# A change to a kernel

A Trainium2 kernel in raw Bass. Each change is traced through the code before it is run; then its result is given, and at the end why.

## The inputs

From the reference program:

~~~python
D_MODEL = 1024
BATCH = 1
SEQ = 256
DEPTH = 1
D_MIX = D_MODEL
D_CONV = D_MIX // 2
CONV_GROUPS = 8
D_GLA = D_MIX - D_CONV
GLA_HEADS = 4
HEAD_V = D_GLA // GLA_HEADS
HEAD_K = HEAD_V // 2
D_GLA_K = GLA_HEADS * HEAD_K
GATE_RANK = 16
GATE_NORMALIZER = 16.0
CHUNK = 64
D_FF = 2816
CONV_WIDTH = 3
EPS = 1e-6
SPLIT_SIZES = (D_CONV, D_CONV, D_CONV,
               D_GLA_K, D_GLA_K, D_GLA, D_GLA,
               GATE_RANK, GATE_RANK)
D_IN = sum(SPLIT_SIZES)
DEPTH_2 = 2
HEAD_DIM = 64
N_HEADS_TOTAL = D_MODEL // HEAD_DIM
N_HEADS_FOX = N_HEADS_TOTAL // 2
N_HEADS_SB = N_HEADS_TOTAL - N_HEADS_FOX
N_HEADS_SWA = N_HEADS_TOTAL
N_KV_SWA = max(1, N_HEADS_SWA // 8)
WINDOW = 128
Q_BLOCK = 128
ROPE_THETA = 500000.0
ROPE_DIM = HEAD_DIM // 4
D_FF_2 = ((8 * D_MODEL // 3 + 127) // 128) * 128
N_EXPERTS = 8
TOP_K = 2
D_FF_EXPERT = 7 * D_MODEL // 2
D_PLE = 256
LN_EPS = 1e-5
N_EVEN = (DEPTH_2 + 1) // 2
N_ODD = DEPTH_2 // 2
DEEPNORM_ALPHA = (2.0 * DEPTH_2) ** 0.25
def setup_inputs(seed=0):
    out = dict(first_inputs(seed))
    for name, value in second_inputs(seed + 1).items():
        if name != "x":
            out[name + "_2"] = value
    return out
def setup_inputs(seed=0):
    import zlib
    import numpy as np
    out = dict(_drawn_inputs(seed))
    spreads = {}
    factors = {'gate_bias_fwd': 3.655, 'gate_bias_bwd': 3.135, 'c_sinks_2': 7.821, 'router_b_2': 6.476}
    for name, (base, spread) in spreads.items():
        noise = np.random.default_rng([zlib.crc32(name.encode()), seed]).standard_normal(out[name].shape)
        drawn = base * np.exp(spread * noise) if base else spread * noise
        out[name] = jnp.asarray(drawn.astype(out[name].dtype))
    for name, factor in factors.items():
        out[name] = (out[name] * factor).astype(out[name].dtype)
    return out
~~~

## The kernel

This version passes the check below. Parts that the changes do not touch are left out, as marked.

~~~python
from contextlib import ExitStack
import concourse.bass as bass
from concourse import mybir
ALU = mybir.AluOpType
ACT = mybir.ActivationFunctionType
F32 = mybir.dt.float32
F32R = mybir.dt.float32r
I32 = mybir.dt.int32
BF16 = mybir.dt.bfloat16
U32 = mybir.dt.uint32
AX_X = mybir.AxisListType.X
P = 128
SEQ, D = 256, 1024
NT = SEQ // P
KD = D // P
NB = 512
# ... lines 17 to 19 left out
GLA_HEADS, HEAD_K, HEAD_V, GLA_CHUNK, RANK = 4, 64, 128, 64, 16
N_GK = GLA_HEADS * HEAD_K
C_GB, C_GC, C_GV, C_Q, C_K, C_V, C_GO, C_LR = 0, 512, 1024, 1536, 1792, 2048, 2560, 3072
# ... lines 23 to 48 left out
def weight_plan(w):
    def wide(m, k, n0, n):
        step = min(k, CHUNK // n) if n < NB else CHUNK // NB
        return (n0, n, [(k0, min(step, k - k0), m) for k0 in range(0, k, step)])
    def project(m, k, n):
        return [wide(m, k, n0, min(NB, n - n0)) for n0 in range(0, n, NB)]
    def gated(m):
        out = []
        for n0 in range(0, D_FF, NB):
            n = min(NB, D_FF - n0)
            out += [wide(m, KD, n0, n), wide(m, KD, D_FF + n0, n)]
        return out
    def ple(i):
        return [wide(w["ple_proj"][i], D_PLE // P, n0, NB) for n0 in range(0, D, NB)] + \
            [wide(w["ple_gate"][i], KD, n0, NB) for n0 in range(0, D, NB)]
# ... lines 64 to 73 left out
MOE_PAIRS = D_EXP // NB
# ... lines 75 to 77 left out
def build(nc, a, out, upto="end"):
# ... lines 79 to 98 left out
    LOOPS = {"w_in": (3, 2 * NB), "w_up": (5, NB), "ffn_up": (5, NB)}
    with ExitStack() as ctx:
# ... lines 101 to 135 left out
        busy = ones_tri[:].bitcast(BF16)
# ... lines 137 to 142 left out
        head_gain = sb("head_gain", [P, HEAD_V])
# ... lines 144 to 153 left out
        (p0, logd, tmp0, cum, e1, e2, e3, qk0, conv_w, gate_w, dec, ss8) = layout(
            at_phase, ("p0", [P, NT, D_IN], F32), ("logd", [P, NT, NB], F32), ("tmp0", [P, NT, NB], F32),
# ... lines 156 to 159 left out
        (kout, st, lrt) = layout(
            o_logd, ("kout", [P, NT, NB], F32),
            ("st", [P, 2, 2, 2 * NT, P], F32),
            ("lrt", [2 * RANK + 1, SEQ], F32))
        (state, q_half) = layout(
            at_xt, ("state", [P, 4, 4, HEAD_V], F32), ("q_half", [P, 2, 4, SEQ], F32))
# ... lines 166 to 185 left out
        (busy_first,) = layout(at_phase, ("busy_first", [P, NB], BF16))
        (sig, p_out) = layout(at_phase, ("sig", [P, 2, NT, NB], F32), ("p_out", [P, NT, D], F32))
        (xn_hi, xn_lo, xg_hi, xg_lo, mh_hi, mh_lo, mg, mh, rw, rw_hi, rw_lo) = layout(
            at_phase, ("xn_hi", [P, NT, D], F32R), ("xn_lo", [P, NT, D], F32R), ("xg_hi", [P, KD, P], F32R),
            ("xg_lo", [P, KD, P], F32R), ("mh_hi", [P, KE, P], F32R), ("mh_lo", [P, KE, P], F32R),
            ("mg", [P, NB], F32), ("mh", [P, 2, NB], F32), ("rw", [P, KD, N_EXP], F32), ("rw_hi", [P, KD, N_EXP], F32R),
# ... lines 192 to 196 left out
        psum = ctx.enter_context(nc.psum_tensor("psum", [P, 8, NB], F32))
        acc = [[psum[:, 2 * s + t, :] for t in range(NT)] for s in range(2)]
        scr = psum[:, 4:8, :]
        def sb_bank(g, u):
            return psum[:, 4 + 2 * (g % SB_SETS) + u, :]
        def sb_banks(g):
            b_ = 4 + 2 * (g % SB_SETS)
            return psum[:, b_:b_ + 2, 0:SCW]
        def acc_t(s, c_):
            return psum[:, 2 * s + c_ // 2, (c_ % 2) * SEQ:(c_ % 2 + 1) * SEQ]
        def acc_tall(s, nc_):
            return psum[:, 2 * s:2 * s + -(-nc_ // 2), :].rearrange("p b (f n) -> p (b f) n", n=SEQ)
        N_BEFORE_MOE = chunk0.get("moe", N_STATIC)
        R_ITEM = MOE_CHUNKS // RING
        def item_width(k):
            down = MOE_UP_CHUNKS <= k < MOE_CHUNKS
            return NB * MOE_DOWN[(k - MOE_UP_CHUNKS) % len(MOE_DOWN)] if down else CHUNK
# ... lines 214 to 245 left out
        def _(sp):
# ... lines 247 to 261 left out
            if "moe" in live:
                def expert(e, r):
                    k = N_BEFORE_MOE
                    for j in range(MOE_PAIRS):
                        for n0 in (j * NB, D_EXP + j * NB):
                            for k0 in (0, 4):
                                load(k, r, moe_up[bass.ds(e, 1), k0 * P:(k0 + 4) * P, n0:n0 + NB]
                                     .rearrange("e (k p) n -> p (e k) n", p=P), 4, NB)
                                k += 1
                    for n0 in (0, NB):
                        k0 = 0
                        for nk in MOE_DOWN:
                            load(k, r, moe_down[bass.ds(e, 1), k0 * P:(k0 + nk) * P, n0:n0 + NB]
                                 .rearrange("e (k p) n -> p (e k) n", p=P), nk, NB)
# ... lines 276 to 287 left out
            for q in range(2):
                sp.wait_ge(S("ple_added"), 3 + q)
                sp.dma_start(out[0, :, q * NB:(q + 1) * NB].rearrange("(t p) n -> p t n", p=P), x[:, :, q * NB:(q + 1) * NB])\
# ... lines 291 to 300 left out
        def _(pool):
# ... lines 302 to 320 left out
            pool.dma_start(head_gain[:], a["gla_head_norm"].broadcast_to([P, HEAD_V])).then_inc(S("head_gain_landed"), 16)
# ... lines 322 to 344 left out
            gc, gv = p0[:, :, C_GC:C_GC + D_HALF], p0[:, :, C_GV:C_GV + D_HALF]
# ... lines 346 to 359 left out
            pool.tensor_tensor(ya, ya, p0[:, :, C_GB:C_GB + D_HALF], ALU.mult).then_inc(S("ya_ready"), 1)
# ... lines 361 to 407 left out
        def _(act):
# ... lines 409 to 444 left out
            def squares(name):
                for bb, cc, n0, n, ps in phase[name]:
                    round_to(cc + len(ps) + 2)
                    wait_used(act, cc + len(ps))
                    for t in range(NT):
                        col = 8 + NT * (n0 // NB) + t
# ... lines 451 to 463 left out
            evacuate("w_lr", p0)
# ... lines 465 to 469 left out
            evacuate("w_in", p0)
# ... lines 471 to 487 left out
            go = p0[:, :, C_GO:C_GO + D_HALF]
# ... lines 489 to 491 left out
            copy(e2[:], psum[:, 0:4, 0:SEQ], ACT.Square).then_inc(S("o_sq"), 1)
# ... lines 493 to 497 left out
            def up_conv(blocks, r):
                (bg, cg, n0, n, _), (bv, cv, _, _, _) = blocks
                j, nc_ = n0 // NB, n // P
# ... lines 501 to 529 left out
            def softmax(q, probs, smx_):
                act.wait_ge(S("at_negm"), q + 1)
                for h in range(8):
                    for t, (c0, c1) in enumerate(((0, P), (P, SCW))):
                        i = copy(probs[:, h, c0:c1], probs[:, h, c0:c1], ACT.Exp, bias=smx_[:, 1, t, h:h + 1],
# ... lines 535 to 562 left out
            def fox_probs(half):
                act.wait_ge(S("fox_negm"), half + 1)
                for h in range(4 * half, 4 * half + 4):
                    for t, (c0, c1) in enumerate(((0, P), (P, SCW))):
                        copy(s_all[:, h, c0:c1], s_all[:, h, c0:c1], ACT.Exp, bias=smx[:, 1, t, h:h + 1],
# ... lines 568 to 603 left out
            def up_gated(blocks, r):
                (bg, cg, n0, n, _), (bv, cv, _, _, _) = blocks
                j, nc_ = n0 // NB, n // P
# ... lines 607 to 670 left out
            def item(i):
                c0, r = N_BEFORE_MOE, i * R_ITEM
                for j in range(MOE_PAIRS):
                    wait_used(act, c0 + 4 * j + 2, r)
                    if j:
                        act.wait_ge(S("mh_ready"), MOE_PAIRS * i + j)
                    copy(mg[:], psum[:, 2 * (j % 2), :], ACT.Silu).then_inc(S("mg_ready"), 1)
                    rounds(4 * j + 4, 4 * j + 6, r)
                    if j:
                        act.wait_ge(S("mh_t"), MOE_PAIRS * i + j)
                        copy(mh_hi[:, 4 * j - 4:4 * j, :], psum[:, 6 + (j - 1) % 2, :].rearrange("p (k n) -> p k n", n=P))\
# ... lines 682 to 685 left out
                copy(mh_hi[:, 4 * j - 4:4 * j, :], psum[:, 6 + (j - 1) % 2, :].rearrange("p (k n) -> p k n", n=P))\
                    .then_inc(S("mh_hi_ready"), 1)
                k = 4 * j + 4
                for n in range(2):
# ... lines 690 to 692 left out
                    wait_used(act, c0 + end, r)
                    copy(ys_hi[:, n * NB:(n + 1) * NB], psum[:, 4 + n, :], scale=gslot[:, 0:1])\
# ... lines 695 to 720 left out
        def _(dve):
# ... lines 722 to 772 left out
            def add_half(h, part):
                cols = slice(h * NB, (h + 1) * NB)
# ... lines 775 to 779 left out
            def follow_add(name):
                for bb, cc, n0, n, ps in phase[name]:
                    round_to(cc + len(ps) + 2)
                    wait_used(dve, cc + len(ps))
                    add_half(n0 // NB, lambda t: acc[bb % 2][t])
# ... lines 785 to 814 left out
            cum_ps = psum[:, 2:4, :].rearrange("p b (f n) -> p (b f) n", n=SEQ)
# ... lines 816 to 833 left out
            dve.memset(st[:], 0.0)
            dve.drain()
            for d, tri in ((0, tri_fwd), (1, tri_bwd)):
                dve.wait_ge(S("gla_scores"), d + 1)
                dve.copy_predicated(st[:, d].rearrange("p a b n -> p (a b) n"),
                                    tri[:].bitcast(I32).unsqueeze(1).broadcast_to([P, 8, P]),
                                    psum[:, 2 * d:2 * d + 2, :].rearrange("p b (k n) -> p (b k) n", n=P))\
# ... lines 841 to 855 left out
            for t in range(NT):
                go = p0[:, t, C_GO:C_GO + D_HALF].rearrange("p (b n) -> p b n", n=HEAD_V)
                TT(go, go, head_gain[:].unsqueeze(1).broadcast_to([P, GLA_HEADS, HEAD_V]), ALU.mult)
            dve.wait_ge(S("o_sq"), 1)
            dve.reduce_sum(ss8[:, 2, :], e2[:].rearrange("p a (b n) -> p (a b) n", n=HEAD_V), AX_X)
            dve.drain()
            TS(ss8[:, 0, :], ss8[:, 2, :], 1.0 / HEAD_V, RMS_EPS, ALU.mult, ALU.add).then_inc(S("o_ms"), 1)
# ... lines 863 to 865 left out
            o8 = e3[:].rearrange("p a (b n) -> p (a b) n", n=HEAD_V)
            for t in range(NT):
                TT(o8[:, 4 * t:4 * t + 4, :].rearrange("p (a b) n -> p a b n", b=2),
                   psum[:, 2 * t:2 * t + 2, 0:SEQ].rearrange("p a (b n) -> p a b n", n=HEAD_V),
                   ss8[:, 2, 4 * t:4 * t + 4].rearrange("p (a b) -> p a b", b=2).unsqueeze(3).broadcast_to([P, 2, 2, HEAD_V]),
# ... lines 871 to 873 left out
            for t in range(NT):
                heads = lambda v: v.rearrange("p (b a n) -> p a b n", a=2, n=HEAD_V)
                TT(heads(y[:, t, D_HALF:D]), o8[:, 4 * t:4 * t + 4, :].rearrange("p (a b) n -> p a b n", b=2),
                   heads(p0[:, t, C_GO:C_GO + D_HALF]), ALU.mult)
# ... lines 878 to 881 left out
            def up_conv(blocks, r):
                (bg, cg, n0, n, _), (bv, cv, _, _, _) = blocks
                j, nc_ = n0 // NB, n // P
# ... lines 885 to 906 left out
            if "w_up" in live:
                rms_before(2, 2)
                dve.wait_ge(S("cw_turned"), 1)
                dve.tensor_copy(cw[:].rearrange("p j k -> p (j k)"), psum[:, 0, 0:3 * 2 * KF]).then_inc(S("cw_ready"), 1)
# ... lines 911 to 929 left out
            def turned_probs(q):
                for h in range(8):
                    dve.wait_ge(S("at_t"), 8 * q + h + 1)
                    dve.tensor_copy(pt2[:, h % 2, :], psum[:, h % 2, 0:SCW]).then_inc(S("at_pt"), 1)
            def attended(q, smx_, column):
# ... lines 935 to 940 left out
                for t in range(NT):
                    i = TT(y[:, t, column:column + 8 * DH].rearrange("p (h n) -> p h n", n=DH),
                           psum[:, 2 + t, :].rearrange("p (h n) -> p h n", n=DH),
# ... lines 944 to 961 left out
            def fox_scores(half):
                hs = slice(4 * half, 4 * half + 4)
                for h in range(4 * half, 4 * half + 4):
                    dve.wait_ge(S("fox_qk"), h + 1)
                    for t, (c0, c1) in enumerate(((0, P), (P, SCW))):
                        i = STT(s_all[:, h, c0:c1], scr[:, h % 4, c0:c1], cq[:, t, h:h + 1], mask_fox[:, c0:c1],
# ... lines 968 to 1038 left out
            def up_gated(blocks, r):
                (bg, cg, n0, n, _), (bv, cv, _, _, _) = blocks
                j, nc_ = n0 // NB, n // P
# ... lines 1042 to 1117 left out
            def take_item(n):
                dve.wait_ge(S("gathered"), 3 * n + 2)
                dve.tensor_copy(xg_lo[:], psum[:, 2:4, :].rearrange("p b (k n) -> p (b k) n", n=P)).then_inc(S("xg_ready"), 1)
            def item(i):
                c0, r = N_BEFORE_MOE, i * R_ITEM
                for j in range(MOE_PAIRS):
# ... lines 1124 to 1127 left out
                    wait_used(dve, c0 + 4 * j + 4, r)
                    if j >= 2:
                        dve.wait_ge(S("mh_t"), MOE_PAIRS * i + j - 1)
                    TT(mh[:, j % 2, :], mg[:], psum[:, 2 * (j % 2) + 1, :], ALU.mult).then_inc(S("mh_ready"), 1)
# ... lines 1132 to 1137 left out
                for n in range(2):
# ... lines 1139 to 1142 left out
                    o = slice(n * NB, (n + 1) * NB)
                    STT(ys_lo[:, o], psum[:, 4 + n, :], gslot[:, 0:1], ys_hi[:, o].bitcast(F32), ALU.mult, ALU.subtract)\
                        .then_inc(S("ys_ready"), 1)
                take_item(i + 1)
                for t in range(NT):
                    dve.wait_ge(S("scattered"), 2 * i + t + 1)
                    TT(y[:, t, :], y[:, t, :], psum[:, 4 * t:4 * t + 2, :].rearrange("p b n -> p (b n)"), ALU.add)\
# ... lines 1150 to 1152 left out
            def lo_h(i, j):
                dve.wait_ge(S("mh_hi_ready"), MOE_PAIRS * i + j + 1)
                TT(mh_lo[:, 4 * j:4 * j + 4, :], psum[:, 6 + j % 2, :].rearrange("p (k n) -> p k n", n=P),
# ... lines 1156 to 1165 left out
            if "moe" in live:
# ... lines 1167 to 1233 left out
                    dve.reduce_sum(eidf[:, k:k + 1], tmp8, AX_X)
                    for src, dst in ((rank1, sc), (comb, cc_)):
                        TT(hot1, src, pick.unsqueeze(1).broadcast_to([P, NT, N_EXP]), ALU.mult)
                        dve.drain()
                        dve.reduce_sum(dst[:, :, N_EXP + k], hot1, AX_X)
                        dve.drain()
                    TS(sc[:, :, N_EXP + k], sc[:, :, N_EXP + k], -1.0 - P, None, ALU.add)
                    dve.drain()
                dve.tensor_copy(route_i[:, 0:3], eidf[:, 0:3])
                dve.drain().then_inc(S("routed"), 1)
                n_items = dve.value_load(route_i[0:1, 3:4], min_val=N_EXP, max_val=ITEMS)
                with dve.Fori(0, ITEMS) as i:
                    with dve.If(i < n_items):
                        item(i)
                    dve.end_ifs()
                me.cap = N_STATIC
                for t in range(NT):
                    for h in range(2):
                        dve.bn_stats(bn[:, t, h, :], y[:, t, h * NB:(h + 1) * NB])
                layer_norm(7, 10, y)
            if "ple1" in live:
                r = n_items * R_ITEM
                me.chunk += RING
                ple(1, 10, r)
        @block.tensor
        def _(pe):
            pe.sem_inc(S("w_used"), RING)
            mm = pe.matmul
            def rows_chunk(bl, i, hi, lo, rc=0, between=None):
                bb, cc, n0, n, ps = bl
                k0, nk, _ = ps[i]
                kmax = ps[-1][0] + ps[-1][1] - 1
                slot = (cc + i) % RING
                pe.wait_ge(S("lo_ready"), RING + cc + i + 1 + RING * rc)
                for kk in range(nk):
                    k = k0 + kk
                    wh = w_hi[:, slot, kk * n:(kk + 1) * n]
                    wl = w_lo[:, slot, kk * n:(kk + 1) * n]
                    for t in range(NT):
                        o = acc[bb % 2][t][:, 0:n]
                        mm(o, hi(k, t), wh, start=(k == 0), stop=False)
                        mm(o, hi(k, t), wl, start=False, stop=False)
                        m = mm(o, lo(k, t), wh, start=False, stop=(k == kmax))
                    if between:
                        between(k)
                m.then_inc(S("w_used"), 1)
            def wait_acc(bb, r=0):
                pe.wait_ge(S(f"acc_free{bb % 2}"), bb // 2 + 1 + r)
            def products(bl, r, hi, lo, r4=None, used=None):
                ra = 0 if r4 is not None else r
                rc = r if r4 is None else r4
                wait_acc(bl[0], ra)
                for i, (k0, _, _) in enumerate(bl[4]):
                    if used:
                        used(k0)
                    rows_chunk(bl, i, hi, lo, rc)
            def cols_chunk(bl, i, r=0):
                bb, cc, n0, n, ps = bl
                k0, nk, _ = ps[i]
                slot = (cc + i) % RING
                pe.wait_ge(S("lo_ready"), RING + cc + i + 1 + RING * r)
                for kk in range(nk):
                    k = k0 + kk
                    for c_ in range(-(-n // P)):
                        w_ = min(P, n - c_ * P)
                        cols = slice(kk * n + c_ * P, kk * n + c_ * P + w_)
                        o = acc_t(bb % 2, c_)[0:w_, :]
                        mm(o, w_hi[:, slot, cols], xt_hi[:, k, :], start=(k == 0 and c_ % 2 == 0), stop=False,
                           skip_group_check=True)
                        mm(o, w_hi[:, slot, cols], xt_lo[:, k, :], start=False, stop=False, skip_group_check=True)
                        m = mm(o, w_lo[:, slot, cols], xt_hi[:, k, :], start=False, stop=(k == KD - 1),
                               skip_group_check=True)
                m.then_inc(S("w_used"), 1)
            def products_t(bl, r):
                wait_acc(bl[0], r)
                for i in range(len(bl[4])):
                    cols_chunk(bl, i, r)
            xh = lambda k, t: xt_hi[:, k, t * P:(t + 1) * P]
            xl = lambda k, t: xt_lo[:, k, t * P:(t + 1) * P]
            hh = lambda k, t: ht_hi[:, k, t * P:(t + 1) * P]
# ... lines 1314 to 1322 stand in the diff
                    pe.wait_ge(S("busy_ready"), 1)
                    keep_warm(BEFORE[m], 7, busy_first)
                    pe.wait_ge(S("ident_ready"), 1)
                else:
                    if m == 1:
                        pe.wait_ge(S("tri_ready"), 1)
                    keep_warm(BEFORE[m])
                for t in range(NT):
                    if t and m:
                        keep_warm(4)
                    pe.wait_ge(S("t_source"), NT * m + t + 1)
                    for g in range(2):
                        for k in range(4):
                            i = turn(scr[:, 2 * t + g, k * P:(k + 1) * P], src[:, t, (4 * g + k) * P:(4 * g + k + 1) * P])
                        i.then_inc(S("t_ready"), 1)
                if m not in (0, 6, 10):
                    keep_warm(7, 3)
                pe.wait_ge(S("xt_ready"), 4 * (m + 1))
            def project(name, hi, lo, used=None):
                split_loop(pe, name, lambda blocks, r: [products(b_, r, hi, lo, used=used) for b_ in blocks])
            operand(0, y)
            project("w_lr", xh, xl)
            wait_phase_evacuated(pe, "w_lr")
            for t in range(NT):
                i = turn(scr[0:2 * RANK, 0, t * P:(t + 1) * P], p0[:, t, C_LR:C_LR + 2 * RANK])
            i.then_inc(S("lr_t"), 1)
            pe.wait_ge(S("lrt_ready"), 1)
            pe.wait_ge(S("lrt_ones"), 1)
            pe.wait_ge(S("gate_w_landed"), 64)
            for t in range(NT):
                i = mm(scr[:, 2 + t, :], lrt[:, t * P:(t + 1) * P], gate_w[:], start=True, stop=True)
            i.then_inc(S("gate_pre"), 1)
            project("w_in", xh, xl)
            wait_phase_evacuated(pe, "w_in")
            pe.wait_ge(S("logd_ready"), 1)
            pe.wait_ge(S("tri_ready"), 1)
            for g in range(4):
                for t in range(NT):
                    o = (g % 2) * SEQ + t * P
                    i = mm(psum[:, 2 + g // 2, o:o + P], logd[:, t, g * P:(g + 1) * P], (tri_fwd if g < 2 else tri_bwd)[:],
                           start=True, stop=True)
            i.then_inc(S("cum_t"), 1)
            for f in range(4):
                for t in range(NT):
# ... lines 1367 to 1372 stand in the diff
                for h in range(GLA_HEADS):
                    lane = slice(HEAD_K * (h % 2), HEAD_K * (h % 2 + 1))
                    for t in range(NT):
                        o = ((h // 2) * NT + t) * P
                        i = mm(psum[:, 2 * d + h % 2, o:o + P], e2[lane, 2 * d + h // 2, t * P:(t + 1) * P],
                               e1[lane, 2 * d + h // 2, t * P:(t + 1) * P], start=True, stop=True)
                i.then_inc(S("gla_scores"), 1)
            pe.wait_ge(S("k_out"), 1)
            for t in range(NT):
# ... lines 1382 to 1387 stand in the diff
                    lane = slice(GLA_CHUNK * (c_ % 2), GLA_CHUNK * (c_ % 2 + 1))
                    for hp in range(2):
                        h = 2 * (g % 2) + hp
                        i = mm(kv_place(g, c_)[HEAD_K * hp:HEAD_K * (hp + 1), :],
                               kout[lane, c_ // 2, g * P + hp * HEAD_K:g * P + (hp + 1) * HEAD_K],
# ... lines 1393 to 1413 stand in the diff
            def up(blocks, r):
                for b_ in blocks:
                    products_t(b_, r)
            if "w_up" in live:
                pe.wait_ge(S("cw_landed"), 16)
                wait_phase_evacuated(pe, "w_out")
                for j in range(3):
                    i = pe.transpose(psum[:, 0, j * 2 * KF:(j + 1) * 2 * KF], cw_rows[:, j, :], ident[0:2 * KF, 0:2 * KF])
                i.then_inc(S("cw_turned"), 1)
                operand(2, y)
# ... lines 1424 to 1429 stand in the diff
                    if q or h >= 4:
                        pe.wait_ge(S("at_s"), 8 * q + h - 3 if h >= 4 else 8 * q)
                    b_ = scr[:, h % 4, :]
                    for t, (c0, c1) in enumerate(((0, P), (P, SCW))):
                        i = mm(b_[:, c0:c1], queries(h)[:, t * P:(t + 1) * P], keys(h)[:, 0:c1 - c0], start=True, stop=True)
                    i.then_inc(S("at_qk"), 1)
            def attend(q, probs, values, pt_):
                def pv(h):
                    pe.wait_ge(S("at_pt"), 8 * q + h + 1)
                    if q and h == 0:
                        pe.wait_ge(S("at_y"), q)
                    o = slice(h * DH, (h + 1) * DH)
                    mm(psum[:, 2, o], pt_[:, h % 2, 0:P], values(h, 0), start=True, stop=True)
                    mm(psum[:, 3, o], pt_[:, h % 2, P:SEQ], values(h, 0), start=True, stop=False)
                    return mm(psum[:, 3, o], pt_[:, h % 2, SEQ:SCW], values(h, 1), start=False, stop=True)
                for h in range(8):
                    pe.wait_ge(S("at_p"), 8 * q + h + 1)
                    if 8 * q + h >= 2:
                        pe.wait_ge(S("at_pt"), 8 * q + h - 1)
                    for k in range(3):
                        i = turn(psum[:, h % 2, k * P:(k + 1) * P], probs[:, h, k * P:(k + 1) * P])
                    i.then_inc(S("at_t"), 1)
                    if h:
                        pv(h - 1)
                pv(7).then_inc(S("at_o"), 1)
            if "ab_in" in live:
                ks_b, qs_b, vs_b, fa_b, ka_b, qa_b, va_b = phase["ab_in"]
                head = lambda m, h: m[DH * (h % 2):DH * (h % 2 + 1), h // 2, :]
                def breaks(g):
                    if g >= SB_SETS:
                        pe.wait_ge(S("sb_taken"), g - SB_SETS + 1)
                    for u in range(2):
                        h = 2 * g + u
                        mm(sb_bank(g, u)[:, 0:SEQ], head(ks_t, h)[:, 0:P], head(qs_t, h), start=True, stop=True)
                        i = mm(sb_bank(g, u)[:, SEQ:SCW], head(ks_t, h)[:, P:SEQ], head(qs_t, h)[:, P:SEQ], start=False, stop=True,
                               skip_group_check=True)
                    i.then_inc(S("sb_z"), 1)
                def exponents(g):
                    pe.wait_ge(S("sb_sp"), g + 1)
                    for u in range(2):
                        o = sb_bank(g, u)
                        s0, s1 = stick[:, g % SB_SETS, u, 0:SEQ], stick[:, g % SB_SETS, u, SEQ:SCW]
                        mm(o[:, P:SEQ], neg_ones[:], s1, start=False, stop=False, skip_group_check=True)
                        mm(o[:, 0:SEQ], neg_from[:], s0, start=False, stop=False, skip_group_check=True)
                        i = mm(o[:, SEQ:SCW], neg_from[:], s1, start=False, stop=True, skip_group_check=True)
                    i.then_inc(S("sb_exponent"), 1)
                def weigh(g):
                    pe.wait_ge(S("sb_a"), g + 1)
                    for u in range(2):
                        h = 2 * g + u
                        v = lambda t: vs[:, t, h * DH:(h + 1) * DH]
                        o = lambda t: sb_bank(g, 0)[:, t * P + u * DH:t * P + (u + 1) * DH]
                        a_ = stick[:, g % SB_SETS, u, :]
                        mm(o(0), a_[:, 0:P], v(0), start=True, stop=True)
                        mm(o(1), a_[:, P:SEQ], v(0), start=True, stop=False)
                        i = mm(o(1), a_[:, SEQ:SCW], v(1), start=False, stop=True)
                    i.then_inc(S("sb_o"), 1)
                def fox_qk(h):
                    if h < 4:
                        pe.wait_ge(S("sb_taken"), 3 + h // 2)
                    else:
                        pe.wait_ge(S("fox_s"), h - 3)
                    b_ = scr[:, h % 4, :]
                    for t, (c0, c1) in enumerate(((0, P), (P, SCW))):
                        mm(b_[:, c0:c1], head(qa_t, h)[:, t * P:(t + 1) * P], head(ka_t, h)[:, 0:c1 - c0], start=(t == 0), stop=False,
                           skip_group_check=True)
                    mm(b_[:, 0:SCW], neg_head[0:N_AB, h, :], gate_hi[:], start=False, stop=False, skip_group_check=True)
                    mm(b_[:, 0:SCW], neg_head[0:N_AB, h, :], gate_lo[:], start=False, stop=True, skip_group_check=True)\
                        .then_inc(S("fox_qk"), 1)
                def fox_turn(h):
                    pe.wait_ge(S("fox_p"), h + 1)
                    if h >= 2:
                        pe.wait_ge(S("fox_pt"), h - 1)
                    for k in range(3):
                        i = turn(acc[va_b[0] % 2][h % 2][:, k * P:(k + 1) * P], s_all[:, h, k * P:(k + 1) * P])
                    i.then_inc(S("fox_t"), 1)
                def fox_pv(h):
                    pe.wait_ge(S("fox_pt"), h + 1)
                    o = slice(h * DH, (h + 1) * DH)
                    to = acc[qa_b[0] % 2]
# ... lines 1510 to 1599 left out
                for g in range(2):
                    scores(g, lambda h: qk2[lane(h), 4 * g + h // 2, :], lambda h: qk2[lane(h), 8 + g, :])
                for g in range(2):
                    attend(g, (s_first, s_more)[g], lambda h, t: p2[:, t, SWA_V + g * DH:SWA_V + (g + 1) * DH], pt2)
            if "c_out" in live:
                operand(8, y)
                project("c_out", xh, xl)
            def gather(part, b0):
                for k in range(KD):
                    for t in range(NT):
                        m = mm(psum[:, b0 + k // 4, (k % 4) * P:(k % 4 + 1) * P], part[:, t, k * P:(k + 1) * P],
                               sel[:, t, :], start=(t == 0), stop=(t == NT - 1))
                m.then_inc(S("gathered"), 1)
            def turn_sel(n):
                pe.wait_ge(S("xg_hi_ready"), n + 1)
                for t in range(NT):
                    turn(psum[:, 6, t * P:(t + 1) * P], sel[:, t, :].bitcast(F32))
                for t in range(NT):
                    m = mm(psum[:, 6, SEQ:SEQ + 1], sel[:, t, :].bitcast(F32), cur_pe[:, t:t + 1], start=(t == 0), stop=(t == NT - 1))
                m.then_inc(S("gathered"), 1)
            def item(i):
                c0, r = N_BEFORE_MOE, i * R_ITEM
                pe.wait_ge(S("xg_ready"), i + 1)
                def chunk(k, o, hi, lo, k0, nk, first, last):
                    pe.wait_ge(S("lo_ready"), RING + c0 + k + 1 + RING * r)
                    slot = (c0 + k) % RING
                    for kk in range(nk):
                        wh, wl = (w[:, slot, kk * NB:(kk + 1) * NB] for w in (w_hi, w_lo))
                        q = k0 + kk
                        mm(o, hi[:, q, :], wh, start=(q == first), stop=False)
                        mm(o, hi[:, q, :], wl, start=False, stop=False)
                        m = mm(o, lo[:, q, :], wh, start=False, stop=(q == last))
                    m.then_inc(S("w_used"), 1)
                def turn_h(j):
                    if j == 0:
                        pe.wait_ge(S("selt_ready"), i + 1)
                    pe.wait_ge(S("mh_ready"), MOE_PAIRS * i + j + 1)
                    if j >= 2:
                        pe.wait_ge(S("mh_split"), MOE_PAIRS * i + j - 1)
                    for k in range(4):
                        m = turn(psum[:, 6 + j % 2, k * P:(k + 1) * P], mh[:, j % 2, k * P:(k + 1) * P])
                    m.then_inc(S("mh_t"), 1)
                for j in range(MOE_PAIRS):
                    if j >= 2:
                        pe.wait_ge(S("mh_ready"), MOE_PAIRS * i + j - 1)
                    elif j == 0:
                        pe.wait_ge(S("y_added"), 2 * i + 1)
                    for h in range(2):
                        for u in range(2):
                            chunk(4 * j + 2 * h + u, psum[:, 2 * (j % 2) + h, :], xg_hi, xg_lo, 4 * u, 4, 0, KD - 1)
                        if h == 0 and j:
                            turn_h(j - 1)
                k = MOE_UP_CHUNKS
                pe.wait_ge(S("y_added"), 2 * i + 2)
                for n in range(2):
                    k0 = 0
                    for nk in MOE_DOWN:
                        pe.wait_ge(S("mh_split"), MOE_PAIRS * i + k0 // 4 + 1)
                        chunk(k, psum[:, 4 + n, :], mh_hi, mh_lo, k0, nk, 0, KE - 1)
                        if k == MOE_UP_CHUNKS:
                            turn_h(MOE_PAIRS - 1)
                        k, k0 = k + 1, k0 + nk
                pe.wait_ge(S("sel_ready"), i + 2)
                gather(xn_hi, 6)
                gather(xn_lo, 2)
                pe.wait_ge(S("ys_ready"), 2 * i + 2)
                for t in range(NT):
                    for n in range(2):
                        for q, part in enumerate((ys_hi, ys_lo)):
                            m = mm(psum[:, 4 * t + n, :], selt[:, t * P:(t + 1) * P], part[:, n * NB:(n + 1) * NB],
                                   start=(q == 0), stop=(q == 1))
                    m.then_inc(S("scattered"), 1)
                turn_sel(i + 1)
            cur_pe = route[:, 232:234]
            if "moe" in live:
                operand(9, x)
                pe.wait_ge(S("rw_split"), 1)
                for k in range(KD):
                    o = scr[0:N_EXP, 0, 0:SEQ]
                    mm(o, rw_hi[:, k, :], xt_hi[:, k, :], start=(k == 0), stop=False)
# ... lines 1680 to 1691 stand in the diff
                mm(scr[:, 1, 8:16], ones[:], sm(0), start=True, stop=False)
# ... lines 1693 to 1703 stand in the diff
                    with pe.If(i < n_items):
                        item(i)
                    pe.end_ifs()
            if "ple1" in live:
                pe.wait_ge(S("y_added"), 2 * n_items + 2)
                ple(1, 10, n_items * R_ITEM)
_INS = ["x", "norm_mix_pre", "norm_mix_post", "norm_ffn_pre", "norm_ffn_post", "w_in", "conv_a", "gate_up_fwd",
        "gate_bias_fwd", "gate_up_bwd", "gate_bias_bwd", "gla_head_norm", "w_out", "w_up", "conv_ffn", "w_down",
        "p_2", "ln_mix_g_2", "ln_mix_b_2", "ln_ffn_g_2", "ln_ffn_b_2", "ab_w_in_2", "ab_b_f_2", "ab_w_out_2",
        "c_w_qkv_2", "c_sinks_2", "c_w_out_2", "ffn_w_gate_up_2", "ffn_w_down_2", "router_w_2", "router_b_2",
        "moe_w_gate_up_2", "moe_w_down_2", "ple_w_gate_2", "ple_w_proj_2"]
UPTO = "end"
def kernel(**inputs):
    import numpy as np
    import concourse.bacc as bacc
    from concourse.bass_utils import run_bass_kernel_spmd as run
    nc = bacc.Bacc("TRN2", target_bir_lowering=False, num_devices=1)
    arrays, args = {}, {}
    for name in _INS:
        arr = np.ascontiguousarray(inputs[name])
        arrays[f"in_{name}"] = arr
        args[name] = nc.dram_tensor(f"in_{name}", arr.shape, mybir.dt.from_np(arr.dtype), kind="ExternalInput").ap()
    inv = np.float32(500000.0) ** (-np.arange(ROPE_HALF, dtype=np.float32) * np.float32(2.0) / np.float32(16.0))
    ang = np.arange(SEQ, dtype=np.float32)[:, None] * inv[None, :].astype(np.float32)
    arrays["in_rope"] = np.stack([np.cos(ang), np.sin(ang)]).astype(np.float32)
    args["rope"] = nc.dram_tensor("in_rope", (2, SEQ, ROPE_HALF), F32, kind="ExternalInput").ap()
    out = nc.dram_tensor("out", (1, SEQ, D), F32, kind="ExternalOutput").ap()
    build(nc, args, out, UPTO)
    r = run(nc, [arrays], core_ids=[0])
    return r.results[0]["out"]
~~~

## The check

Each version is built for the chip and then run in the instruction-level simulator with its race detector on. The run must end, and the outputs must be finite and agree with the reference within bounds. A version can fail by a data race, a semaphore race, a deadlock, NaN or inf, wrong values, a read of memory that it has not written, or a refusal by the build. The simulator fills memory that was never written with NaN and refuses most reads of bytes that still belong to an earlier tile.

## Change 1, to the kernel above

~~~diff
--- before.py
+++ after.py
@@ -1314,9 +1314,9 @@
             hl = lambda k, t: ht_lo[:, k, t * P:(t + 1) * P]
             def turn(o, i):
                 return pe.transpose(o, i, ident[:])
-            def keep_warm(n, bank=7, of=busy):
+            def keep_warm(n, bank=7, of=busy, c0=0):
                 for _ in range(n):
-                    mm(psum[:, bank, :], of[:, 0:P], of[:], start=True, stop=True)
+                    mm(psum[:, bank, c0:NB], of[:, 0:P], of[:, 0:NB - c0], start=True, stop=True)
             BEFORE = (20, 14, 18, 24, 18, 28, 4, 14, 18, 28, 24)
             def operand(m, src):
                 if m == 0:
@@ -1367,6 +1367,7 @@
                     i = turn(scr[:, 1 + f // 2, (f % 2) * SEQ + t * P:(f % 2) * SEQ + (t + 1) * P],
                              p0[:, t, C_Q + f * P:C_Q + (f + 1) * P])
             i.then_inc(S("qk_t"), 1)
+            keep_warm(26)
             pe.wait_ge(S("q_in"), 1)
             pe.wait_ge(S("k_in"), 1)
             for d in range(2):
@@ -1382,6 +1383,7 @@
                 for g in range(4):
                     i = turn(scr[:, 3 * t, g * P:(g + 1) * P], e3[:, g, t * P:(t + 1) * P])
                 i.then_inc(S("kout_t"), 1)
+            keep_warm(4, 5)
             pe.wait_ge(S("kout_ready"), 2)
             for g in range(4):
                 for c_ in ((0, 1, 2) if g < 2 else (3, 2, 1)):
@@ -1393,21 +1395,26 @@
                                p0[lane, c_ // 2, C_V + h * HEAD_V:C_V + (h + 1) * HEAD_V], start=True, stop=True)
             i.then_inc(S("gla_kv"), 1)
             pe.wait_ge(S("st_ready"), 2)
+            gla_out = lambda t, h: psum[:, 2 * t + h % 2, (h // 2) * HEAD_V:(h // 2 + 1) * HEAD_V]
+            for t in range(NT):
+                for h in range(GLA_HEADS):
+                    v = p0[:, t, C_V + h * HEAD_V:C_V + (h + 1) * HEAD_V]
+                    for d in range(2):
+                        mm(gla_out(t, h), st[:, d, h % 2, (h // 2) * NT + t, :], v, start=(h < 2 and d == 0), stop=False,
+                           skip_group_check=True)
             pe.wait_ge(S("q_half_ready"), 1)
             pe.wait_ge(S("state_ready"), 1)
             for t in range(NT):
                 for h in range(GLA_HEADS):
-                    o = psum[:, 2 * t + h % 2, (h // 2) * HEAD_V:(h // 2 + 1) * HEAD_V]
-                    v = p0[:, t, C_V + h * HEAD_V:C_V + (h + 1) * HEAD_V]
                     lane = slice(HEAD_K * (h % 2), HEAD_K * (h % 2 + 1))
-                    parts = [(st[:, d, h % 2, (h // 2) * NT + t, :], v) for d in range(2)]
+                    parts = []
                     for c_ in (2 * t, 2 * t + 1):
                         for d in range(2):
                             if c_ != (0 if d == 0 else 3):
                                 g = 2 * d + h // 2
                                 parts.append((q_half[lane, c_ % 2, g, t * P:(t + 1) * P], state[lane, g, c_, :]))
                     for k, (l, r_) in enumerate(parts):
-                        i = mm(o, l, r_, start=(k == 0), stop=(k == len(parts) - 1))
+                        i = mm(gla_out(t, h), l, r_, start=False, stop=(k == len(parts) - 1), skip_group_check=True)
                 i.then_inc(S("gla_o"), 1)
             operand(1, y)
             project("w_out", xh, xl)
@@ -1424,6 +1431,7 @@
                 pe.wait_ge(S("cw_ready"), 1)
                 split_loop(pe, "w_up", up)
             if "w_down" in live:
+                keep_warm(9)
                 project("w_down", hh, hl, lambda k0: pe.wait_ge(S("ht_ready"), k0 // 4 + 1))
             def scores(q, queries, keys):
                 for h in range(8):
@@ -1680,12 +1688,14 @@
                     mm(o, rw_hi[:, k, :], xt_lo[:, k, :], start=False, stop=False)
                     m = mm(o, rw_lo[:, k, :], xt_hi[:, k, :], start=False, stop=(k == KD - 1))
                 m.then_inc(S("logits"), 1)
+                keep_warm(10, 0)
                 turn_p(1)
                 pe.wait_ge(S("logit_rows_ready"), 1)
                 for t in range(NT):
                     m = pe.transpose(scr[:, 0, SEQ + t * N_EXP:SEQ + (t + 1) * N_EXP], logit_rows[:, t * P:(t + 1) * P],
                                      ident[0:N_EXP, 0:N_EXP])
                 m.then_inc(S("logits_turned"), 1)
+                keep_warm(9, 0)
                 pe.wait_ge(S("chosen"), 1)
                 sm = lambda t: route[:, 80 + 8 * t:88 + 8 * t]
                 mm(scr[:, 1, 0:8], tri_excl[:], sm(0), start=True, stop=True)
@@ -1693,11 +1703,13 @@
                 mm(scr[:, 1, 8:16], tri_excl[:], sm(1), start=False, stop=True)
                 mm(scr[:, 1, 16:24], ones[:], sm(0), start=True, stop=False)
                 mm(scr[:, 1, 16:24], ones[:], sm(1), start=False, stop=True).then_inc(S("ranks"), 1)
+                keep_warm(16, 0)
                 pe.wait_ge(S("sel_ready"), 1)
                 pe.wait_ge(S("ppt_ready"), 2)
                 gather(xn_hi, 6)
                 gather(xn_lo, 2)
                 turn_sel(0)
+                keep_warm(6, 0)
                 pe.wait_ge(S("counted"), 1)
                 n_items = pe.value_load(route_i[0:1, 3:4], min_val=N_EXP, max_val=ITEMS)
                 with pe.Fori(0, ITEMS) as i:
~~~

### Trace

1. Hunks in order.
   - `keep_warm` gains `c0=0`; its output is `psum[:, bank, c0:NB]` and its moving operand is `of[:, 0:NB - c0]`.
   - `keep_warm(26)` after `qk_t` writes bank 7.
   - `keep_warm(4, 5)` after `kout_t` writes bank 5.
   - The GLA output matmuls are split. The `st` by `v` products go to banks 0 to 3 after `st_ready` 2. The `q_half` by `state` products follow the other two waits, with `start=False`.
   - `keep_warm(9)` before `w_down` writes bank 7.
   - Four calls in the MoE prologue (10, 9, 16, 6 trips) write bank 0.
   - No semaphore count changes.

2. `keep_warm` signature. With `c0=0` the slices are `0:512` on both sides. The output is 512 fp32 columns, exactly one 2 KiB bank. Old calls such as `keep_warm(BEFORE[m], 7, busy_first)` keep their meaning, and no printed call passes `c0`. The new calls read `busy`, a bitcast of `ones_tri`. Is it written before the first new call? The PE has passed `pe.wait_ge(S("tri_ready"), 1)` ahead of `cum_t`. Later operands, up to `BEFORE[10]`, still read `busy`, so its bytes stay reserved through the MoE part.

3. `keep_warm(26)` on bank 7. Earlier contents are `mm(scr[:, 2 + t, :], lrt..., gate_w...)`, where t=1 is bank 7. The reader turns this into `logd`, and PE waited `pe.wait_ge(S("logd_ready"), 1)` before the cumulative matmuls. The `qk_t` transposes write `scr[:, 1 + f // 2]`, so f=0,1 is bank 5 and f=2,3 is bank 6. The readers that start on `qk_t` touch banks 5 and 6, a different bank from 7. The next real tenant of bank 7 is `turn(scr[:, 3 * t, ...])` with t=1. It is issued later on PE, and the Trainium skill's TensorE page states that matmuls start and complete in program order. The junk is overwritten before `kout_t`. This closes.

4. `keep_warm(4, 5)` on bank 5, which held the transposed q (f=0 covers columns 0 to 255, f=1 covers 256 to 511). Is anything still reading q there? PE passed `pe.wait_ge(S("q_in"), 1)` before the score matmuls, which read `e1`, the scaled q for both directions (`2 * d + h // 2`, rows 0 to 3). It then passed `k_out`. Both come before the new call. The open possibility is `q_half`, whose producer lines are left out and whose semaphore is waited later. It needs the same four scaled rows as `e1` (g = 0..3), and `e1` is complete in SBUF for the printed score matmuls. Nothing printed shows a second read of bank 5. The `kout_t` transposes sit in banks 4 and 7 (3*t = 0, 3), so the junk does not touch what their reader takes.

5. Where do the `kv` products sit? `kv_place` is left out. Twelve (g, c_) pairs of 128 columns need 1536 columns, three banks. They are issued after `kout_ready` 2 but before `pe.wait_ge(S("st_ready"), 2)`. Banks 0 to 3 are then full of scores: d=0 fills banks 0,1 and d=1 fills 2,3, at offsets ((h//2)*2+t)*128 = 0,128,256,384. `copy_predicated` reads those up to `st_ready` 2. Placement of `kv` there would depend on an order other than the printed wait. The printed order of waits fits `kv` in banks 4 to 7. The definition is unseen, so a small doubt remains, because the new products reach banks 0 to 3 before `state_ready`.

6. Early `st` products, operands. `st` is complete at `st_ready` 2: memset, drain, then two predicated copies. `v` is `p0[:, t, C_V + ...]`, columns 2048 to 2559, evacuated before `wait_phase_evacuated(pe, "w_in")` and already used as the right operand of the `kv` products. The gain multiply changes only the `C_GO` columns from 2560 on. The previous readers of banks 0 to 3 are the copies into `st`, finished at the same wait. `cum_ps` in banks 2,3 had already been replaced by the scores. Reads are closed, with step 5's reservation.

7. Flags by hand, t=0.
   - h=0, d=0: `start=True` in bank 0, columns 0 to 127. This clears the bits of the whole bank over all four quadrants and overwrites. d=1 accumulates.
   - h=1, d=0: `start=True` in bank 1, columns 0 to 127; d=1 accumulates.
   - h=2, d=0: no start, bank 0, columns 128 to 255. The bits there are clear from h=0, so this overwrites the old scores; d=1 accumulates.
   - h=3: the same in bank 1.
   - t=1 repeats this in banks 2 and 3.

   Would the old `start=(k == 0)` on h=2 have been harmful here? It would have cleared head 0's bits while that sum was still open. The new condition `h < 2 and d == 0` starts once per bank, the idiom the Trainium skill's PSUM page gives for two groups with disjoint columns. All outputs span 128 partitions, so no quadrant is partly covered.

8. Second pass. `parts` for t=0: c_=0 gives only d=1, c_=1 gives both, three in all. For t=1: c_=2 gives both, c_=3 gives only d=0, again three. It is never empty, so `stop` lands on k=2 for every head. All are `start=False`, and the bits for each head's 128 columns were set in the first pass. No PE instruction lies between the passes except waits. Each output is therefore two `st` terms plus three `state` terms, the same five terms in the same order as before. `skip_group_check=True` is on both passes.

9. Row tiles. `lane` is 0:64 for even h and 64:128 for odd h. Even h writes bank 2t, odd h bank 2t+1. Could two 64-row tiles meet in one bank? Successive heads alternate banks and row halves together, so each bank sees only one half-row tile plus the full-row products issued before it. The full-row products occupy every row group. No two disjoint row tiles share a bank.

10. `gla_o`. `i` is the k=2 matmul of h=3 in each t, so there are still two increments. At the first, banks 0,1 are final, because the first pass for all t precedes. PE then writes only banks 2,3 until the second.

11. `keep_warm(9)` before `w_down`. The `up` products use `acc_t`, banks 0 to 3. The last printed tenant of bank 7 is `operand(2, y)`, whose consumers are covered by `pe.wait_ge(S("xt_ready"), 4 * (m + 1))`. `w_down` accumulates in `acc`, banks 0 to 3. The conv code on ACT and DVE is partly omitted, but no printed line gives it bank 7.

12. MoE calls on bank 0. Logits are in bank 4 (`scr[0:N_EXP, 0, 0:SEQ]`), transposed logits in bank 4, ranks in bank 5, gathers in 6,7 and 2,3, `turn_sel` in bank 6. None is bank 0. Old bank 0 data are `acc` sums feeding `x`, whose transposes `operand(9, x)` has consumed. `turn_p(1)` is the question, since its target is omitted and two `keep_warm` calls follow it before `ppt_ready` 2. That wait stands directly before `gather(xn_hi, 6)` and `gather(xn_lo, 2)`, which is consistent with a target among banks 6, 7, 2, 3. It also explains why bank 0 replaces the default 7 here.

13. After `turn_sel(0)`, six matmuls hit bank 0 while DVE's `take_item` reads banks 2,3, so the banks are disjoint. Item 0 writes bank 0 with its own start at q=0, in PE order. The scattered sums in bank 0 begin only inside items. No wait was removed or crossed, so no cycle is introduced.

14. Weighing. The riskiest access is the early write to banks 0 to 3 before `state_ready`. The copies into `st` are covered by `pe.wait_ge(S("st_ready"), 2)`, and the accumulation is right through one start per bank. Remaining doubt lies in the omitted `kv_place`, `turn_p` and `q_half` lines. No printed line shows a fault, so the forecast is a pass.

Verdict before the run: it passes the check (chance of passing: 85 in 100).

### Result

The version passed the check. It also gave the right result on a Trainium2 chip.

## Why change 1 passed

A near version failed with a data race:

~~~text
PsumBankConflict: PSUM bank conflict (core 0): DVE READ(psum) and the earlier PE WRITE(psum) both use PSUM bank 7, partitions 0-31, and nothing orders them: the earlier instruction is PE instruction #498 and engine DVE is only synchronized with PE instructions through #470.
Prior Instruction I-4910 :  PE Matmult out=[dt.float32@psum_set+3840:[[4096, 128], [1, 256]]] in=[dt.bfloat16@ones_tri_56_set:[[512, 128], [1, 256]], dt.bfloat16@ones_tri_56_set:[[512, 128], [1, 128]]] start_tensor_calc=True stop_tensor_calc=True tile_size=(128, 128) tile_position=(0, 0) 
[cut]
~~~

From that version to this one:

~~~diff
--- before.py
+++ after.py
@@ -1395,14 +1395,18 @@
                                p0[lane, c_ // 2, C_V + h * HEAD_V:C_V + (h + 1) * HEAD_V], start=True, stop=True)
             i.then_inc(S("gla_kv"), 1)
-            keep_warm(28, 7, c0=SEQ)
             pe.wait_ge(S("st_ready"), 2)
+            gla_out = lambda t, h: psum[:, 2 * t + h % 2, (h // 2) * HEAD_V:(h // 2 + 1) * HEAD_V]
+            for t in range(NT):
+                for h in range(GLA_HEADS):
+                    v = p0[:, t, C_V + h * HEAD_V:C_V + (h + 1) * HEAD_V]
+                    for d in range(2):
+                        mm(gla_out(t, h), st[:, d, h % 2, (h // 2) * NT + t, :], v, start=(h < 2 and d == 0), stop=False,
+                           skip_group_check=True)
             pe.wait_ge(S("q_half_ready"), 1)
             pe.wait_ge(S("state_ready"), 1)
             for t in range(NT):
                 for h in range(GLA_HEADS):
-                    o = psum[:, 2 * t + h % 2, (h // 2) * HEAD_V:(h // 2 + 1) * HEAD_V]
-                    v = p0[:, t, C_V + h * HEAD_V:C_V + (h + 1) * HEAD_V]
                     lane = slice(HEAD_K * (h % 2), HEAD_K * (h % 2 + 1))
-                    parts = [(st[:, d, h % 2, (h // 2) * NT + t, :], v) for d in range(2)]
+                    parts = []
                     for c_ in (2 * t, 2 * t + 1):
                         for d in range(2):
@@ -1411,5 +1415,5 @@
                                 parts.append((q_half[lane, c_ % 2, g, t * P:(t + 1) * P], state[lane, g, c_, :]))
                     for k, (l, r_) in enumerate(parts):
-                        i = mm(o, l, r_, start=(k == 0), stop=(k == len(parts) - 1))
+                        i = mm(gla_out(t, h), l, r_, start=False, stop=(k == len(parts) - 1), skip_group_check=True)
                 i.then_inc(S("gla_o"), 1)
             operand(1, y)
~~~

The easiest place to break is the stretch after `i.then_inc(S("gla_kv"), 1)`. The near version put `keep_warm(28, 7, c0=SEQ)` there. Its message names a PE write at `psum_set+3840`, which is 7 * 512 + 256: bank 7, columns 256 to 511. DVE was synchronized only through #470, and #498 is 28 later, the length of that loop. The DVE read is likely of the `kv` products released by `gla_kv`; `kv_place` is left out. Half a bank gives no protection. The message counts bank and partitions, and the PSUM skill page says disjoint columns of one bank and quadrant still collide.

This version puts useful matmuls there instead, after `pe.wait_ge(S("st_ready"), 2)`. They write banks 0 to 3 through `gla_out`. The last printed readers of those banks are the two `copy_predicated` calls into `st`, which the wait covers. `kv_place` is left out, but the clean run reports no conflict between these writes and the reads of the `kv` products after `gla_kv`.

The split sums also hold. `start=(h < 2 and d == 0)` starts once per bank, and heads 2 and 3 overwrite where the bits are clear. The second pass adds three terms per head with `start=False`. This is the one-`first_mm` idiom of the PSUM skill page.

The trace in hindsight. Steps 5 to 8 decided it: banks 0 to 3 are free at `st_ready` 2, and each bank is started once. Step 13 is false in "No wait was removed or crossed": none was removed, but the 16 `st` by `v` matmuls now run ahead of `q_half_ready` and `state_ready`. The order of the waits is unchanged, so its finding of no cycle stands. Step 4 guessed at the producer of `q_half`, step 5 at `kv_place`, and step 12 at `turn_p`. The passing run reports no conflict from them. The near message adds that DVE reads bank 7 in this stretch, which fits step 5's banks 4 to 7 but does not name the exact placement.

To carry over. When PE work is moved or added behind a semaphore increment, list by whole bank and quadrant what the released engine may still be reading, since disjoint columns do not separate them. When sums sharing a bank and quadrant are split into passes, check that only the first matmul in that bank and quadrant has `start=True`.
